# A change to a kernel

A Trainium2 kernel in raw Bass. Each change is traced through the code before it is run; then its result is given, and at the end why.

## The inputs

From the reference program:

~~~python
D_MODEL = 1024
BATCH = 1
SEQ = 256
DEPTH = 1
RET_WIDTH = D_MODEL
RET_HEADS = 8
RET_HEAD_DIM = RET_WIDTH // RET_HEADS
RET_CHUNK = 128
ROPE_BASE = 10000.0
LRU_WIDTH = D_MODEL
LRU_BLOCKS = 8
LRU_BLOCK_DIM = LRU_WIDTH // LRU_BLOCKS
LRU_C = 8.0
CONV_WIDTH = 4
MIX_WIDTH = RET_WIDTH + LRU_WIDTH
IN_SPLITS = (RET_WIDTH, 2 * RET_WIDTH, 3 * RET_WIDTH, 4 * RET_WIDTH, 4 * RET_WIDTH + LRU_WIDTH)
IN_WIDTH = 4 * RET_WIDTH + 2 * LRU_WIDTH
NORM_EPS = 1e-6
DEPTH_2 = 2
CTX_LEN = 256
GRID_W = 64
N_BRANCH = 3
BRANCH_W = D_MODEL // 2
HEAD_DIM = 64
ML_HEADS = 4
ML_HEAD_DIM = BRANCH_W // ML_HEADS
ML_CHUNK = 64
GQA_HEADS = BRANCH_W // HEAD_DIM
GQA_KV_HEADS = 2
GQA_GROUP = GQA_HEADS // GQA_KV_HEADS
NA_HEADS = BRANCH_W // HEAD_DIM
NA_WIN_R = 8
NA_WIN_C = 16
Q_BLOCK = 128
ROPE_THETA = 10000.0
FFN_DIM = ((8 * D_MODEL // 3 + 127) // 128) * 128
CONV_K = 3
EPS = 1e-6
IN_SPLITS_2 = tuple(sum(IN_SIZES[:i + 1]) for i in range(len(IN_SIZES) - 1))
def setup_inputs(seed=0):
    out = dict(first_inputs(seed))
    for name, value in second_inputs(seed + 1).items():
        if name != "x":
            out[name + "_2"] = value
    return out
def setup_inputs(seed=0):
    import zlib
    import numpy as np
    out = dict(_drawn_inputs(seed))
    spreads = {}
    factors = {'conv_b': 2.829,
     'gate_a_b': 34.225,
     'gate_x_b': 23.445,
     'g_post_ffn_2': 2.762,
     'g_ml_out_2': 3.097,
     'g_q_2': 8.0,
     'g_k_2': 8.0,
     'na_rpb_2': 25.557,
     'conv_b_2': 5.458}
    for name, (base, spread) in spreads.items():
        noise = np.random.default_rng([zlib.crc32(name.encode()), seed]).standard_normal(out[name].shape)
        drawn = base * np.exp(spread * noise) if base else spread * noise
        out[name] = jnp.asarray(drawn.astype(out[name].dtype))
    for name, factor in factors.items():
        out[name] = (out[name] * factor).astype(out[name].dtype)
    return out
~~~

## The kernel

This version passes the check below. Parts that the changes do not touch are left out, as marked.

~~~python
from contextlib import ExitStack
import numpy as np
import concourse.bass as bass
from concourse import mybir
F32 = mybir.dt.float32
F32R = mybir.dt.float32r
ACT = mybir.ActivationFunctionType
ALU = mybir.AluOpType
AX = mybir.AxisListType
P = 128
D = 1024
KD = D // P
T = 256
NT = T // P
TT = 2 * T
# ... lines 16 to 24 stand in the diff
MH = 4
AH = 8
HD = 64
BW = 512
FF = 2816
FB = FF // P
# ... lines 31 to 48 left out
TAT, NTAB = {}, 0
# ... lines 50 to 65 left out
def chunk(name, l, first, end, tiles=KD):
# ... lines 67 to 69 left out
    for first, end in ((KD, 2 * KD), (0, KD // 2), (KD // 2, KD)):
# ... lines 71 to 85 left out
NPIECES = len(stream())
FIRST_MERGE = stream().index(("w_in_2", 0, 9, 0))
LAST_OUT = stream().index(("w_out", 0, 0, KD // 2))
FIRST_GA = stream().index(("w_in_2", 0, 3, 0))
# ... lines 90 to 96 stand in the diff
        at += [FIRST_MERGE + first + 4 + 2 * i // 3 for i in range(6)]
    for c in range(FB // 2):
# ... lines 99 to 104 stand in the diff
    base = (nc.sbuf_base + 31) // 32 * 32
    KB = 1024
    def sb(name, shape, at, dt=F32):
        return nc.alloc_sbuf_tensor_at(name, shape, dt, offset=base + int(at))
    resid = [sb("resid_c", [P, NT, D], 0), sb("resid_x", [P, NT, D], 8 * KB)]
# ... lines 110 to 114 left out
    R = 96 * KB
    C = R + 88.0625 * KB
    decay = sb("decay", [P, HEADS, T], 0)
    xT_hi = sb("xT_hi", [P, KD, T], 16 * KB, F32R)
    xT_lo = sb("xT_lo", [P, KD, T], 24 * KB, F32R)
    gatew = sb("gatew", [P, 2, HEADS, P], 32 * KB)
    xc = sb("xc", [P, HEADS, T], 40 * KB)
    mix_hi = sb("mix_hi", [P, 2 * KD, T], R, F32R)
    mix_lo = sb("mix_lo", [P, 2 * KD, T], R + 16 * KB, F32R)
    lru_r = sb("lru_r", [P, HEADS, T], R)
    lru_i = sb("lru_i", [P, HEADS, T], R + 16 * KB)
    qT = sb("qT", [P, HEADS, T], R + 32 * KB)
# ... lines 127 to 140 stand in the diff
    o_mix = sb("o_mix", [P, 2 * NT, D], S)
    merged = sb("merged", [P, KD, TT], S)
    aq = sb("aq", [P, 2 * NT, BW], S)
    ak = sb("ak", [P, 2 * NT, P], S + 8 * KB)
    kdup = sb("kdup", [P, 2 * NT, 2 * P], S + 10 * KB)
# ... lines 146 to 173 left out
    at = [C]
# ... lines 175 to 180 left out
    tab = small("tab", [P, NTAB])
# ... lines 182 to 184 left out
    c_rows = small("c_rows", [P, 2, D])
    mod_w = small("mod_w", [P, MOD_SLOTS, D])
# ... lines 187 to 190 left out
    ss = small("ss", [P, 64])
    rs = small("rs", [P, 64])
    att = small("att", [P, 4, 4])
    eps = small("eps", [P, 1])
    rows_at = at[0]
    rows = small("rows", [P, 5, TT])
    gain_mix = sb("gain_mix", [P, 2, D], R + 56.0625 * KB)
    gain_ffn = sb("gain_ffn", [P, 2, D], rows_at)
    junk_mix = sb("junk_mix", [P, 4, COLS], R + 16 * KB)
    nqT_lo = [sb(f"nqT_lo{j}", [P, TT], rows_at + (4 + 2 * j) * KB if j < 3 else R + 38 * KB, F32R) for j in range(4)]
    diag = sb("diag", [P, 2 * NT, P], rows_at + 8 * KB)
# ... lines 202 to 207 stand in the diff
        return o_mix[:, t, :] if which == "mix" else o_ffn[t // 2][:, t % 2, :]
    def junk_of(which, t):
        return junk_mix[:, t, :] if which == "mix" else probT[:, t % 2, :]
    def tokens(x, k, xs):
        if x is mg_hi or x is mg_lo:
# ... lines 213 to 230 left out
        half = slice(h % 2 * HD, h % 2 * HD + HD)
# ... lines 232 to 235 left out
        half = slice(h % 2 * HD, h % 2 * HD + HD)
# ... lines 237 to 255 left out
    def V(name, i=0, n=1):
        return vec[:, VAT[name] + i:VAT[name] + i + n]
    bank = [es.enter_context(nc.psum_tensor(f"bank{b}", [P, 512], F32)) for b in range(8)]
    bank_filled = [es.enter_context(nc.semaphore(f"bank_filled{b}")) for b in range(8)]
    bank_drained = [es.enter_context(nc.semaphore(f"bank_drained{b}")) for b in range(8)]
    raw_loaded = [es.enter_context(nc.semaphore(f"raw_loaded{s}")) for s in range(RING)]
    hi_ready = es.enter_context(nc.semaphore("hi_ready"))
# ... lines 263 to 268 stand in the diff
    gatew_loaded = es.enter_context(nc.semaphore("gatew_loaded"))
    decay_loaded = es.enter_context(nc.semaphore("decay_loaded"))
    rowg_loaded = es.enter_context(nc.semaphore("rowg_loaded"))
    x_loaded = [es.enter_context(nc.semaphore(f"x_loaded{t}")) for t in range(NT)]
    ctx_loaded = es.enter_context(nc.semaphore("ctx_loaded"))
    gout_loaded = es.enter_context(nc.semaphore("gout_loaded"))
# ... lines 275 to 281 stand in the diff
            self.name, self.sem, self.n = name, es.enter_context(nc.semaphore(name)), 0
        def next(self, key):
            self.n += 1
            plan[(self.name, key)] = (self.name, self.n)
            return self.sem, 1
        def at(self, key):
            assert planning or (self.name, key) in plan, (self.name, key)
            name, n = plan.get((self.name, key), (self.name, 1))
            return by_name[name], n
# ... lines 291 to 297 left out
    conv_ready = Counter("conv_ready")
# ... lines 299 to 313 left out
    lru_a = Counter("lru_a")
# ... lines 315 to 329 left out
    ml_y = Counter("ml_y")
    c_ready = Counter("c_ready")
    neg_max = Counter("neg_max")
    post_ms = Counter("post_ms")
# ... lines 334 to 339 stand in the diff
    resid_ready = Counter("resid_ready")
    ret_hi = Counter("ret_hi")
    ret_root = Counter("ret_root")
# ... lines 343 to 346 left out
    xT_hi_ready = Counter("xT_hi_ready")
    xT_ready = Counter("xT_ready")
    xn_ready = Counter("xn_ready")
# ... lines 350 to 355 left out
    zo_ready = Counter("zo_ready")
    eps_ready = Counter("eps_ready")
    signals = (acol_ready, ak_raw, ak_ready, aq_ready, bias_used, conv_done, conv_mid, conv_ready, exp_done,
# ... lines 359 to 365 stand in the diff
    by_name.update({f"bank_drained{b}": bank_drained[b] for b in range(8)})
    uses = [0] * 8
    turn = {"rot": 0, "acc": 0, "gemm": 0, "side": 0, "ret": 0, "score": 0, "turned": 0, "out": 0}
    pools = {"rot": [0, 1, 2, 3, 4, 5], "acc": [6, 7], "gemm": [0, 1, 2, 3], "side": [4, 5], "ret": [4, 5, 6, 7],
# ... lines 370 to 372 left out
    def take(pe, key, pool="rot"):
        b = pools[pool][turn[pool] % len(pools[pool])]
        turn[pool] += 1
        if uses[b]:
            pe.wait_ge(bank_drained[b], uses[b])
        uses[b] += 1
        plan[("bank", key)] = b, uses[b]
        return bank[b]
# ... lines 381 to 385 left out
    def psum(key):
        return bank[plan.get(("bank", key), (0, 1))[0]]
    def filled_at(key):
        kind, b, n, _ = plan.get(("filled", key), ("bank", 0, 1, 0))
        return bank_filled[b] if kind == "bank" else piece_used, n
    def drained_at(key):
        b, n = plan.get(("bank", key), (0, 1))
        return bank_drained[b], n
    def ffn_lag(l):
        last = l == LAYERS - 1
        return int(last), lambda c: slice(T * (c % 2), T * (c % 2) + T) if last else slice(0, TT)
    class Beside:
        def __init__(self, steps, every=1, skip=0):
            self.steps, self.every, self.n = steps, every, -skip
        def slot(self):
            self.n += 1
            if self.n > 0 and int(self.n / self.every) > int((self.n - 1) / self.every):
                next(self.steps, None)
        def finish(self):
            for _ in self.steps:
                pass
    class Steps:
# ... lines 408 to 410 left out
        def next(self):
            return self.tell(self.chain, self.chain.n)
        def tell(self, counter, key):
            inc = counter.next(key)
            self.at = counter.name, counter.n
            return inc
        def drain(self, key):
            b, n = plan.get(("bank", key), (0, 1))
            self.at = f"bank_drained{b}", n
            return bank_drained[b], 1
        def last(self):
            return by_name[self.at[0]], self.at[1]
        def mark(self, counter, key):
            plan[(counter.name, key)] = self.at
    A, W = Steps("act_chain"), Steps("dve_chain")
# ... lines 426 to 432 stand in the diff
            for p in range(NPIECES):
                s = p % RING
                if p >= RING:
# ... lines 436 to 453 stand in the diff
            def split_lo(i, s, first):
                pool.wait_ge(hi_ready, i * RING + s + 1)
                if not first:
                    pool.wait_ge(piece_used, (i - 1) * RING + s + 1)
                nc.gpsimd.tensor_tensor(w_lo[:, s, 0, :], w_raw[:, s, 0:COLS], w_hi[:, s, 0, :].bitcast(F32),
                                        ALU.subtract).then_inc(lo0_ready, 1)
# ... lines 460 to 465 left out
        def _(pe):
            def gemm(banks, tiles, x_hi, x_lo, weights_stationary, beside=None, inputs=None,
# ... lines 468 to 475 left out
                for some, of in order:
                    for p in some:
# ... lines 478 to 485 left out
                        for key, subs in of:
# ... lines 487 to 501 left out
                            elif p == n - 1 and closes:
                                mm.then_inc(*filled(key))
                                b, count = plan[("filled", key)][1:3]
# ... lines 505 to 512 left out
            def gemm_T(key, xs, x_hi, x_lo, n=4, tiles=KD, **more):
                gemm(blocks_T(key, n, None, xs), tiles, x_hi, x_lo, True, **more)
            def gemm_tok(key, tts, x_hi, x_lo, tiles=KD, cols=COLS, at=0, **more):
                per = 512 // cols
                banks = []
                for g in range(len(tts) // per):
# ... lines 519 to 528 stand in the diff
                        mm = pe.transpose(ps[:, j * T + t * P:j * T + (t + 1) * P],
                                          xn1[:, t, (2 * g + j) * P:(2 * g + j + 1) * P], ident)
                mm.then_inc(*filled(("xT", g)))
            xs = slice(0, T)
# ... lines 533 to 542 stand in the diff
                ps = take(pe, ("rs", h), "ret")
                pe.matmul(ps[:, 0:T], kT[:, h, 0:P], qT[:, h, :], start=True, stop=True)
                mm = pe.matmul(ps[:, T:T + P], kT[:, h, P:T], qT[:, h, P:T], start=True, stop=True)
                mm.then_inc(*filled(("rs", h)))
            def ret_out(h):
                pe.wait_ge(*drained_at(("rs", h)))
# ... lines 549 to 575 left out
            def gemm_by_groups(banks, l, which):
# ... lines 577 to 579 left out
                for gi, of in enumerate(groups(l, which)):
                    a, b = of[0] * P, (of[-1] + 1) * P
                    for p in range(n):
# ... lines 583 to 590 left out
                        for key, pool_, subs, stationary in banks:
# ... lines 592 to 612 left out
                            elif done:
                                mm.then_inc(*filled(key))
                                if gi == 0:
                                    b_, count = plan[("filled", key)][1:3]
# ... lines 617 to 647 left out
            def out_last():
                at = pieces[0]
                for t in range(NT):
                    for c in range(2):
# ... lines 652 to 669 left out
                        else:
                            mm.then_inc(*filled(key))
                            b, count = plan[("filled", key)][1:3]
                            plan[("filled", key)] = ("bank", b, count, at + 1)
            early = Beside(retention_early(), RET_EVERY, 0)
# ... lines 675 to 685 stand in the diff
            early.finish()
            for c in (10, 11):
                gemm_tok(("in", c), [0, 1], xT_hi, xT_lo, beside=late)
            for c in range(2):
                gemm_tok(("out", c), [0, 1], mix_hi, mix_lo, beside=late, first_k=KD, closes=False,
                         inputs=None if c else lambda p: lru_y.at(KP * p + KP - 1))
            late.finish()
            for c in range(2):
                if c == 1:
                    norm_T(0, "mix", 0, "ret")
                gemm_tok(("out", c), [0, 1], mix_hi, mix_lo, tiles=4, opens=False, closes=False,
                         inputs=None if c else lambda p: drained_at(("ry", KP * p + KP - 1)))
# ... lines 698 to 708 left out
            for l in range(LAYERS):
# ... lines 710 to 732 left out
                def attention(kind, v_, prob):
# ... lines 734 to 738 left out
                    def a_scores(h, t):
                        n, cols = keys(t), slice(t * P, (t + 1) * P)
# ... lines 741 to 783 left out
                first = [((("kv", l), g), "acc", [(slice(j * T, (j + 1) * T), slice(0, T),
# ... lines 785 to 881 left out
                gemm_by_groups([(key, "acc" if g < 2 and not last else "rot", subs, True) for g, (key, subs) in enumerate(up)], l, "ffn")
# ... lines 883 to 891 left out
        def _(act):
            a = nc.scalar
            def split_hi(upto):
                while hi_done[0] < min(upto, NPIECES):
                    p = hi_done[0]
                    act.wait_ge(raw_loaded[p % RING], 16 * (p // RING + 1))
                    if p >= RING:
                        act.wait_ge(piece_used, p - RING + 1)
                    a.activation(w_hi[:, p % RING].rearrange("p k n -> p (k n)"), w_raw[:, p % RING, :],
                                 ACT.Copy).then_inc(hi_ready, 1)
# ... lines 902 to 933 stand in the diff
                for g in range(2):
# ... lines 935 to 949 stand in the diff
                    ahead(key)
                    act.wait_ge(*filled_at(key))
                    b = 4 * (c - 6) + 2 * g
                    a.activation(glT[:, b:b + 2, :], psum(key)[:].rearrange("p (b t) -> p b t", b=2), ACT.Silu)\
                        .then_inc(*A.drain(key))
            def tok(c, dst, func):
                half = slice(0, COLS) if c < 6 else slice(COLS, D)
                for g in range(2):
                    key = (("in", c), g)
                    ahead(key)
                    act.wait_ge(*filled_at(key))
                    a.activation(dst[:, g, half], psum(key)[:], func).then_inc(*A.drain(key))
            def ret_sqrt(h):
                ahead(("ro", h))
                act.wait_ge(*ret_var.at(h))
                a.activation(bnst[:, h % 2, 6:8], bnst[:, 2 + h % 2, 0:2], ACT.Sqrt).then_inc(*A.tell(ret_root, h))
            def ret_mix(h):
                ahead(("ry", h))
                act.wait_ge(*filled_at(("ry", h)))
                a.activation(mix_hi[:, h, :], psum(("ry", h))[:, 0:T], ACT.Copy).then_inc(*A.tell(ret_hi, h))
            def lru_mix(n):
                act.wait_ge(*lru_gated.at(n))
# ... lines 972 to 978 stand in the diff
                act.wait_ge(*lru_ix.at(n))
                a.activation(xc[:, n, :], lru_r[:, n, :], ACT.Exp, scale=lam[:, 1, n:n + 1]).then_inc(*A.tell(lru_e2, n))
                if n % 4 == 3:
                    split_hi(20 + n // 4)
            act.wait_ge(*A.last())
            for n in range(HEADS):
                a.activation(lru_r[:, n, :], lru_r[:, n, :], ACT.Exp, scale=lam[:, 0, n:n + 1]).then_inc(*A.tell(lru_a, n))
            tok(4, v1, ACT.Copy)
            act.wait_ge(*lru_clamped.at(0))
            a.activation(xc[:], xc[:], ACT.Sqrt, bias=1.0).then_inc(*A.tell(lru_mult, 0))
# ... lines 989 to 998 left out
            ret_mix(2)
            silu_T(7)
            ret_mix(3)
# ... lines 1002 to 1007 stand in the diff
            tok(11, sg, ACT.Silu)
            ret_sqrt(6)
            ret_mix(4)
            ret_sqrt(7)
            ret_mix(5)
            act.wait_ge(*drained_at(("rs", HEADS - 1)))
            act.dma_start(resid[0][:], ctx_in).then_inc(ctx_loaded, 16)
# ... lines 1015 to 1018 left out
            for t in range(NT):
                a.activation(sg[:, t, :], resid[0][:, t, :], ACT.Square, accum_out=ss[:, 56 + t:57 + t]).then_inc(*A.next())
# ... lines 1021 to 1097 left out
            for l in range(LAYERS):
# ... lines 1099 to 1254 left out
                def merge(b, beside=None):
                    per = 512 // nq
                    def gates(half):
                        def gate(g, key):
                            if b == 0:
                                if half == 0 and g == 0:
                                    act.wait_ge(*filled_at(("mh", l, MH - 1, 1, len(q_tts) // 2 - 1)))
                                dst = merged[:, 4 * half + g * per:4 * half + (g + 1) * per, t0:TT]
                            else:
                                if half:
                                    act.wait_ge(*gate_used.at((l, b, 0, g)))
                                elif b == 2:
                                    act.wait_ge(*gate_used.at((l, 1, 1, g)))
                                dst = ptmp[:, g * per:(g + 1) * per, t0:TT]
                            a.activation(dst, psum(key)[:].rearrange("p (b t) -> p b t", b=per), ACT.Tanh, scale=0.5)\
                                .then_inc(*A.drain(key))
                        slots([(("zg", l, b, half), g) for g in range(4 // per)], gate, beside=beside)
# ... lines 1272 to 1292 left out
                def merged_halves(half):
                    for k in range(4 * half, 4 * half + 4):
                        ahead((("br", l, 2, half), 4 // (512 // nq) - 1))
                        act.wait_ge(*merged_sum.at((l, half)))
                        dst = tokens(hT_hi, k, slice(t0, TT)) if half else mg_hi[:, k, t0:TT]
                        src = by_half(merged, k, t0) if half else merged[:, k, t0:TT]
# ... lines 1299 to 1306 left out
                for c in range(FB // 2 + lag):
                    if c < FB // 2:
                        for g in range(4 // per):
# ... lines 1310 to 1314 left out
                            for j in range(per):
                                q = g * per + j
                                blk = 2 * c + q % 2 + (FB if q >= 2 else 0)
                                a.activation(conv[:, q, conv_cols(c)], psum(key)[:, j * nq:(j + 1) * nq], ACT.Identity,
                                             scale=V(f"ffn_w{l}", 2 * FB + blk), bias=V(f"ffn_b{l}", blk))\
# ... lines 1320 to 1331 left out
        def _(dve):
            v = nc.vector
            lo_done = [0]
            def split_lo(upto):
                while lo_done[0] < min(upto, NPIECES):
                    p = lo_done[0]
                    dve.wait_ge(hi_ready, p + 1)
                    v.tensor_tensor(w_lo[:, p % RING, 1, :], w_raw[:, p % RING, COLS:KP * COLS],
                                    w_hi[:, p % RING, 1, :].bitcast(F32), ALU.subtract).then_inc(lo1_ready, 1)
                    lo_done[0] += 1
            def ahead(key, more=0):
# ... lines 1343 to 1359 stand in the diff
            dve.wait_ge(*W.last())
            v.tensor_tensor(lam[:, 2, :], lam[:, 2, :], lam[:, 3, :], ALU.add).then_inc(*W.next())
            dve.wait_ge(*W.last())
            v.tensor_scalar(lam[:, 0, :], lam[:, 2, :], -8.0, None, ALU.mult).then_inc(*W.next())
            v.tensor_scalar(lam[:, 1, :], lam[:, 2, :], -16.0, None, ALU.mult).then_inc(*W.tell(lam_scaled, 0))
            after = mod_after()
            def modulations():
                for m in range(LAYERS * MOD_BLOCKS):
# ... lines 1368 to 1378 stand in the diff
                        mm.then_inc(*(W.next() if s < sets - 1 else (mod_used, 1)))
                        yield
            mods = modulations()
            def mod_ops(n):
                for _ in range(n):
                    next(mods, None)
            def mod_bias(l, j0, j1, sets, done):
                dve.wait_ge(mod_used, done)
                b = V(f"b_mod{l}", j0, j1 - j0).unsqueeze(2).to_broadcast([P, j1 - j0, sets])
# ... lines 1388 to 1414 stand in the diff
                dve.wait_ge(*filled_at(key))
                ps = psum(key)
                if h >= 2:
                    ahead(("ro", h - 2))
                    dve.wait_ge(*filled_at(("ro", h - 2)))
                v.tensor_tensor(sT[:, h % 2, 0:T], ps[:, 0:T], decay[:, h, :], ALU.mult).then_inc(*W.next())
                v.tensor_tensor(sT[:, h % 2, T:T + P], ps[:, T:T + P], decay[:, h, 0:P], ALU.mult).then_inc(*W.drain(key))
            def ret_stats(h):
                key = ("ro", h)
                ahead(key)
                dve.wait_ge(*filled_at(key))
# ... lines 1426 to 1452 left out
            def ret_lo(h):
                ahead(("ry", h))
                dve.wait_ge(*ret_hi.at(h))
                v.tensor_tensor(mix_lo[:, h, :], psum(("ry", h))[:, 0:T], mix_hi[:, h, :].bitcast(F32), ALU.subtract)\
                    .then_inc(*W.drain(("ry", h)))
# ... lines 1458 to 1460 left out
            def lru_input(n):
                ahead(("gate", n))
                dve.wait_ge(*drained_at(("gate", n)))
                v.tensor_tensor(lru_i[:, n, :], lru_i[:, n, :], xc[:, n, :], ALU.mult).then_inc(*W.tell(lru_ix, n))
            def lru_gating(n):
                ahead((("in", 6 + n // 4), n % 4 // 2))
                dve.wait_ge(*drained_at((("in", 6 + n // 4), n % 4 // 2)))
                v.tensor_tensor(xc[:, n, :], xc[:, n, :], glT[:, n, :], ALU.mult).then_inc(*W.tell(lru_gated, n))
            def lru_lo(n):
# ... lines 1470 to 1496 stand in the diff
            for n in range(4, HEADS):
                lru_input(n)
            mod_ops(2)
            split_lo(21)
            dve.wait_ge(*lru_e2.at(HEADS - 1))
            v.tensor_scalar(xc[:], xc[:], 1.0, -1.0, ALU.min, ALU.mult).then_inc(*W.tell(lru_clamped, 0))
# ... lines 1503 to 1535 stand in the diff
            ret_gate(3)
# ... lines 1537 to 1542 stand in the diff
            for n in range(4, HEADS):
                lru_lo(n)
            split_lo(36)
# ... lines 1546 to 1551 stand in the diff
            split_lo(41)
            mod_ops(2)
            rotated(9, kT, k_ready, 2)
            split_lo(44)
# ... lines 1556 to 1699 left out
            for l in range(LAYERS):
# ... lines 1701 to 2074 left out
                for c in range(FB // 2 + lag):
                    for g in range(4 // per if c < FB // 2 else 0):
# ... lines 2077 to 2081 left out
                        for tap in (0, 2):
                            if tap == 2:
                                dve.wait_ge(*W.last())
                            for j in range(per):
# ... lines 2086 to 2089 left out
                                src, dst = (ps[:, :, 0:T - 1], cv[:, :, 1:T]) if tap == 0 else (ps[:, :, 1:T], cv[:, :, 0:T - 1])
# ... lines 2091 to 2108 left out
def pieces_of(w, cols):
    w = np.asarray(w)
    cols = np.asarray(cols)
    block = np.where(cols >= 0, w[:, np.maximum(cols, 0)], np.zeros((), w.dtype))
    return block.reshape(-1, KP, P, COLS).transpose(0, 2, 1, 3).reshape(-1, P, KP * COLS)
def chunk_columns(name, c):
    r = np.arange
    if name == "w_in":
        first = [8, 9, 0, 2, 4, 6, 10, 11, 1, 3, 5, 7][c]
        return r(first * COLS, (first + 1) * COLS)
    if name == "w_in_2":
# ... lines 2120 to 2124 left out
        if c == 0:
            gates = np.full(256, -1)
# ... lines 2127 to 2129 left out
        if c < 9:
            first = [None, aq, mq, mk, mv, mo, nq + BW, nq + 2 * BW, nq][c]
# ... lines 2132 to 2172 left out
def shape_tables():
# ... lines 2174 to 2182 left out
    half = HD // 2
    inv = (10000.0 ** (-np.arange(0, half, 2) / half)).astype(np.float32)
    sign = np.concatenate([-np.ones(16), np.ones(16)] * 2)
    for n in range(NT):
        tok = n * P + i
        r = ((tok // GRID).astype(np.float32)[:, None] * inv).astype(np.float64)
        c = ((tok % GRID).astype(np.float32)[:, None] * inv).astype(np.float64)
        ang = np.concatenate([r, r, c, c], axis=1)
        t[:, TAT["rope_cos"] + n * HD:TAT["rope_cos"] + (n + 1) * HD] = np.cos(ang)
# ... lines 2192 to 2198 stand in the diff
    return t.astype(np.float32), rot.astype(np.float32), decay.astype(np.float32)
def window_bias(rpb):
    rpb = np.asarray(rpb)
    p = np.arange(P)
# ... lines 2203 to 2208 left out
def kernel(**inputs):
# ... lines 2210 to 2212 left out
    tab, rot, decay = shape_tables()
# ... lines 2214 to 2246 left out
~~~

## The check

Each version is built for the chip and then run in the instruction-level simulator with its race detector on. The run must end, and the outputs must be finite and agree with the reference within bounds. A version can fail by a data race, a semaphore race, a deadlock, NaN or inf, wrong values, a read of memory that it has not written, or a refusal by the build. The simulator fills memory that was never written with NaN and refuses most reads of bytes that still belong to an earlier tile.

## Change 1, to the kernel above

~~~diff
--- before.py
+++ after.py
@@ -16,9 +16,9 @@
 COLS = 512
 KP = 2
 RING = 4
-RET_EVERY, RET_SKIP, GA_EVERY, ML_EVERY, NA_EVERY, NA_SKIP, GA_SKIP = 4, 2, 1, 1, 2, 8, 6
+RET_EVERY, RET_SKIP, GA_EVERY, ML_EVERY, NA_EVERY, NA_SKIP, GA_SKIP, GATE_EVERY = 4, 2, 1, 1, 2, 8, 6, 2
 MOD_BLOCKS = 6 * D // P
-MOD_SLOTS = 2
+MOD_SLOTS, EARLY_MODS, EARLY_SLOTS = 2, 16, 4
 BOTH_MODS = 2 * KD
 EPS = 1e-6
 HEADS = 8
@@ -90,7 +90,7 @@
 FIRST_DOWN = stream().index(("w_down", 0, 0, 0))
 FIRST_UP = stream().index(("w_up", 0, 0, 0))
 def mod_after():
-    at = [3, 3, 8, 10, 12, 15, 20, 21, 23, 26, 28, 36, 37, 41, 42, 46]
+    at = [5, 6, 7, 9, 12, 15, 18, 21, 24, 27, 30, 34, 37, 40, 42, 44]
     at += [FIRST_GA + 7 + 3 * i // 4 for i in range(8)]
     at += [FIRST_MERGE + 4, FIRST_MERGE + 6]
     for first in (4, 12, 18, 24, 30):
@@ -99,6 +99,12 @@
         at += [FIRST_UP + 4 * c + 5 + i for i in range(2 if c < 4 else 4)]
     at += [FIRST_DOWN + 4 + i for i in range(4)]
     return at
+def mod_place(m):
+    if m < EARLY_MODS:
+        return m % EARLY_SLOTS, m // EARLY_SLOTS + 1, m - EARLY_SLOTS if m >= EARLY_SLOTS else None
+    n = m - EARLY_MODS
+    slot = n % MOD_SLOTS
+    return slot, EARLY_MODS // EARLY_SLOTS + n // MOD_SLOTS + 1, m - MOD_SLOTS if n >= MOD_SLOTS else m - EARLY_SLOTS
 def build(nc, wst, mods_in, c_in, x_in, ctx_in, vec_in, tab_in, rot_in, decay_in, gatew_in, rowg_in, gout_in, bias_in, out, plan,
           planning):
     es = ExitStack()
@@ -127,14 +133,12 @@
     kT = sb("kT", [P, HEADS, T], R + 40 * KB)
     v1 = sb("v1", [P, NT, D], R + 48 * KB)
     sg = sb("sg", [P, NT, D], R + 56 * KB)
-    xlT = sb("xlT", [P, HEADS, T + 3], R + 64 * KB)
     glT = sb("glT", [P, HEADS, T], R + 73 * KB)
     rot = sb("rot", [P, 2, T], R + 81 * KB)
     rot_tmp = sb("rot_tmp", [P, 2, T], R + 83 * KB)
     sT = sb("sT", [P, 2, 3 * P], R + 85 * KB)
     xn1 = sb("xn1", [P, NT, D], R + 32 * KB)
-    xt_tmp = sb("xt_tmp", [P, KD, T], R + 48 * KB)
-    onrm = sb("onrm", [P, 2, T], R + 68 * KB)
+    mod_w3 = sb("mod_w3", [P, D], R + 68 * KB)
     gout_row = sb("gout_row", [P, D], R + 64 * KB)
     S = R
     ntmp_low = sb("ntmp_low", [P, 4, TT], S)
@@ -202,6 +206,9 @@
     conv = sb("conv", [P, 4, TT], rows_at)
     lam = sb("lam", [P, 4, HEADS], rows_at)
     bnst = sb("bnst", [P, 4, 8], rows_at + 128)
+    onrm = sb("onrm", [P, 2, T], rows_at + 1 * KB)
+    mod_w2 = sb("mod_w2", [P, D], rows_at + 4 * KB)
+    mod_slot = [mod_w[:, 0, :], mod_w[:, 1, :], mod_w2[:], mod_w3[:]]
     junk_rows = sb("junk_rows", [P, D], rows_at)
     ident = tab[:, TAT["ident"]:TAT["ident"] + P]
     def o_of(which, t):
@@ -263,6 +270,7 @@
     lo0_ready = es.enter_context(nc.semaphore("lo0_ready"))
     lo1_ready = es.enter_context(nc.semaphore("lo1_ready"))
     piece_used = es.enter_context(nc.semaphore("piece_used"))
+    ident_loaded = es.enter_context(nc.semaphore("ident_loaded"))
     tab_loaded = es.enter_context(nc.semaphore("tab_loaded"))
     vec_loaded = es.enter_context(nc.semaphore("vec_loaded"))
     rot_loaded = es.enter_context(nc.semaphore("rot_loaded"))
@@ -275,7 +283,7 @@
     bias_loaded = [es.enter_context(nc.semaphore(f"bias_loaded{s}")) for s in range(BIAS_SLOTS)]
     out_stored = es.enter_context(nc.semaphore("out_stored"))
     c_loaded = es.enter_context(nc.semaphore("c_loaded"))
-    mod_loaded = [es.enter_context(nc.semaphore(f"mod_loaded{s}")) for s in range(MOD_SLOTS)]
+    mod_loaded = [es.enter_context(nc.semaphore(f"mod_loaded{s}")) for s in range(EARLY_SLOTS)]
     mod_used = es.enter_context(nc.semaphore("mod_used"))
     class Counter:
         def __init__(self, name):
@@ -334,6 +342,9 @@
     post_root = Counter("post_root")
     probT_used = Counter("probT_used")
     qk_hi = Counter("qk_hi")
+    square_ready = Counter("square_ready")
+    swapped = Counter("swapped")
+    taps_begun = Counter("taps_begun")
     q_ready = Counter("q_ready")
     qk_root = Counter("qk_root")
     qk_ss = Counter("qk_ss")
@@ -359,7 +370,7 @@
                fT_hi_ready, fT_ready, ffn_prod, ffn_silu, floor_ready, gate_used, h1_ready, hT_hi_ready, hT_ready,
                hT_tmp_ready, k_ready, lam_ready, lam_scaled, log_ready, lru_a, lru_clamped, lru_e2, lru_gated, lru_hi,
                lru_ix, lru_mult, lru_y, merged_hi, merged_ready, merged_sum, ml_e, ml_exp, ml_root, ml_ss, ml_w_ready,
-               ml_y, c_ready, neg_max, post_ms, post_root, probT_used, qk_hi, q_ready,
+               ml_y, c_ready, neg_max, post_ms, post_root, probT_used, qk_hi, square_ready, swapped, taps_begun, q_ready,
                qk_root, qk_ss, resid_ready, ret_hi, ret_root, ret_var, ret_y, root_ready, rows_ready, xT_hi_ready,
                xT_ready, xn_ready, diag_ready, yT_hi_ready, yT_ready, gcol_ready, gain_ready, stat_ready, zo_ready, eps_ready)
     by_name = {c.name: c.sem for c in signals}
@@ -426,7 +437,8 @@
     with nc.Block() as block:
         @block.sync
         def _(sp):
-            sp.dma_start(tab[:], tab_in).then_inc(tab_loaded, 16)
+            sp.dma_start(resid[1][:, 1, :], x_in[:, 1, :]).then_inc(x_loaded[1], 16)
+            sp.dma_start(tab[:, 0:P], tab_in[:, 0:P]).then_inc(ident_loaded, 16)
             sp.dma_start(vec[:], vec_in).then_inc(vec_loaded, 16)
             after = mod_after()
             m = 0
@@ -436,18 +448,21 @@
                     sp.wait_ge(lo0_ready, p - RING + 1)
                     sp.wait_ge(lo1_ready, p - RING + 1)
                 sp.dma_start(w_raw[:, s, :], wst[p]).then_inc(raw_loaded[s], 16)
-                if p == RING - 1:
+                if p == RING:
+                    sp.dma_start(c_rows[:], c_in).then_inc(c_loaded, 16)
+                if p == RING + 2:
                     sp.dma_start(rot[:], rot_in).then_inc(rot_loaded, 16)
-                    sp.dma_start(c_rows[:], c_in).then_inc(c_loaded, 16)
+                    sp.dma_start(tab[:, P:NTAB], tab_in[:, P:NTAB]).then_inc(tab_loaded, 16)
                 if p == 2 * RING - 1:
                     sp.dma_start(gatew[:], gatew_in).then_inc(gatew_loaded, 16)
                 if p == 4 * RING - 1:
                     sp.dma_start(decay[:], decay_in).then_inc(decay_loaded, 16)
                     sp.dma_start(rowg[:], rowg_in).then_inc(rowg_loaded, 16)
                 while m < len(after) and after[m] <= p:
-                    if m >= MOD_SLOTS:
-                        sp.wait_ge(mod_used, m - MOD_SLOTS + 1)
-                    sp.dma_start(mod_w[:, m % MOD_SLOTS, :], mods_in[m]).then_inc(mod_loaded[m % MOD_SLOTS], 16)
+                    slot, _, earlier = mod_place(m)
+                    if earlier is not None:
+                        sp.wait_ge(mod_used, earlier + 1)
+                    sp.dma_start(mod_slot[slot], mods_in[m]).then_inc(mod_loaded[slot], 16)
                     m += 1
         @block.gpsimd
         def _(pool):
@@ -519,10 +534,9 @@
                     banks.append(((key, g), [(slice(j * cols, (j + 1) * cols), slice(at, at + cols),
                                               slice(tts[g * per + j] * P, (tts[g * per + j] + 1) * P)) for j in range(per)]))
                 gemm(banks, tiles, x_hi, x_lo, False, **more)
-            pe.wait_ge(tab_loaded, 16)
-            for t in range(NT):
-                pe.wait_ge(*xn_ready.at(("b1", t)))
+            pe.wait_ge(ident_loaded, 16)
             for g in range(KD // 2):
+                pe.wait_ge(*xn_ready.at(("b1", g // 2)))
                 ps = take(pe, ("xT", g))
                 for j in range(2):
                     for t in range(NT):
@@ -533,10 +547,14 @@
             def gate(n):
                 pe.wait_ge(*conv_ready.at(n))
                 pe.wait_ge(gatew_loaded, 16)
-                ps = take(pe, ("gate", n))
+                ps = take(pe, ("gate", n), "acc")
                 pe.matmul(ps[:, 0:T], gatew[:, 0, n, :], xc[:, n, :], start=True, stop=True)
                 mm = pe.matmul(ps[:, T:2 * T], gatew[:, 1, n, :], xc[:, n, :], start=True, stop=True)
                 mm.then_inc(*filled(("gate", n)))
+            def gates(first, end):
+                for n in range(first, end):
+                    gate(n)
+                    yield
             def ret_scores(h):
                 pe.wait_ge(*q_ready.at(h // 2))
                 pe.wait_ge(*k_ready.at(h // 2))
@@ -675,11 +693,12 @@
             late = Beside(retention_late(), RET_EVERY, RET_SKIP)
             gemm_T(("in", 0), xs, xT_hi, xT_lo, inputs=xT_ready.at)
             gemm_T(("in", 1), xs, xT_hi, xT_lo)
-            for c in (2, 3):
-                gemm_T(("in", c), xs, xT_hi, xT_lo)
-                for n in range(4 * (c - 2), 4 * (c - 1)):
-                    gate(n)
-            gemm_tok(("in", 4), [0, 1], xT_hi, xT_lo)
+            gemm_T(("in", 2), xs, xT_hi, xT_lo)
+            first_gates, last_gates = Beside(gates(0, 4), GATE_EVERY), Beside(gates(4, HEADS), GATE_EVERY)
+            gemm_T(("in", 3), xs, xT_hi, xT_lo, beside=first_gates)
+            first_gates.finish()
+            gemm_tok(("in", 4), [0, 1], xT_hi, xT_lo, beside=last_gates)
+            last_gates.finish()
             gemm_tok(("in", 5), [0, 1], xT_hi, xT_lo, beside=early)
             for c in (6, 7, 8, 9):
                 gemm_T(("in", c), xs, xT_hi, xT_lo, beside=early)
@@ -902,32 +921,29 @@
                     hi_done[0] += 1
             def ahead(key):
                 split_hi(plan.get(("filled", key), (0, 0, 0, 0))[3] + RING - 1)
-            for t in range(NT):
-                act.dma_start(resid[1][:, t, :], x_in[:, t, :]).then_inc(x_loaded[t], 16)
-            for t in range(NT):
-                act.wait_ge(x_loaded[t], 16)
-                a.activation(xn1[:, t, :], resid[1][:, t, :], ACT.Square, accum_out=ss[:, t:t + 1]).then_inc(*A.next())
+            act.dma_start(resid[1][:, 0, :], x_in[:, 0, :]).then_inc(x_loaded[0], 16)
             act.wait_ge(*eps_ready.at(0))
+            a.activation(rs[:, 60:61], eps[:], ACT.Sqrt).then_inc(*A.next())
+            act.wait_ge(x_loaded[0], 16)
+            a.activation(xn1[:, 0, :], resid[1][:, 0, :], ACT.Square, accum_out=ss[:, 0:1]).then_inc(*A.next())
             act.wait_ge(*A.last())
+            act.wait_ge(*square_ready.at(0))
             a.activation(rs[:, 0:2], ss[:, 0:2], ACT.Sqrt, scale=1.0 / D, bias=eps[:]).then_inc(*A.tell(root_ready, "b1"))
             act.wait_ge(vec_loaded, 16)
             for g in range(KD // 2):
-                ahead(("xT", g))
+                split_hi(g + 1)
                 act.wait_ge(*filled_at(("xT", g)))
                 ps = psum(("xT", g))
                 for j in range(2):
                     k = 2 * g + j
-                    a.activation(xt_tmp[:, k, :], ps[:, j * T:(j + 1) * T], ACT.Copy, scale=V("norm_in_g", k))\
-                        .then_inc(*(A.drain(("xT", g)) if j else A.next()))
-                act.wait_ge(*A.last())
-                a.activation(xT_hi[:, 2 * g:2 * g + 2, :], xt_tmp[:, 2 * g:2 * g + 2, :], ACT.Copy)\
-                    .then_inc(*A.tell(xT_hi_ready, g))
-            split_hi(RING)
+                    a.activation(xT_hi[:, k, :], ps[:, j * T:(j + 1) * T], ACT.Copy, scale=V("norm_in_g", k))\
+                        .then_inc(*(A.tell(xT_hi_ready, g) if j else A.next()))
             a.activation(lam[:, 0, :], V("lambda", 0, HEADS), ACT.Abs).then_inc(*A.next())
             act.wait_ge(*A.last())
             a.activation(lam[:, 1, :], lam[:, 0, :], ACT.Exp, scale=-1.0).then_inc(*A.next())
             act.wait_ge(*A.last())
             a.activation(lam[:, 2, :], lam[:, 1, :], ACT.Ln, bias=1.0).then_inc(*A.tell(lam_ready, 0))
+            split_hi(RING + 1)
             act.wait_ge(c_loaded, 16)
             a.activation(c_rows[:], c_rows[:], ACT.Silu).then_inc(*A.tell(c_ready, 0))
             def lru_in(c):
@@ -935,15 +951,25 @@
                     key = (("in", c), g)
                     ahead(key)
                     act.wait_ge(*filled_at(key))
-                    b = 4 * c + 2 * g
-                    a.activation(xlT[:, b:b + 2, 3:T + 3], psum(key)[:].rearrange("p (b t) -> p b t", b=2), ACT.Copy)\
-                        .then_inc(*A.drain(key))
+                    for j in range(2):
+                        n = 4 * c + 2 * g + j
+                        a.activation(xc[:, n, :], psum(key)[:, j * T:(j + 1) * T], ACT.Identity, scale=V("conv_w", 24 + n),
+                                     bias=V("conv_b", n)).then_inc(*(A.tell(taps_begun, n // 2) if j else A.next()))
             def lru_gate(n):
                 key = ("gate", n)
                 ahead(key)
                 act.wait_ge(*filled_at(key))
                 a.activation(lru_r[:, n, :], psum(key)[:, 0:T], ACT.Sigmoid, bias=V("gate_a_b", n)).then_inc(*A.next())
                 a.activation(lru_i[:, n, :], psum(key)[:, T:2 * T], ACT.Sigmoid, bias=V("gate_x_b", n)).then_inc(*A.drain(key))
+            def swap(c, dst, i):
+                for g in range(2):
+                    key = (("in", c), g)
+                    ahead(key)
+                    act.wait_ge(*filled_at(key))
+                    b = 2 * (i + g)
+                    ps = psum(key)[:].rearrange("p (b t) -> p b t", b=2)
+                    a.activation(dst[0:HD, b:b + 2, :], ps[HD:P, :, :], ACT.Copy).then_inc(*A.next())
+                    a.activation(dst[HD:P, b:b + 2, :], ps[0:HD, :, :], ACT.Copy).then_inc(*A.tell(swapped, key))
             def silu_T(c):
                 for g in range(2):
                     key = (("in", c), g)
@@ -972,7 +998,11 @@
                 a.activation(mix_hi[:, HEADS + n, :], xc[:, n, :], ACT.Copy).then_inc(*A.tell(lru_hi, n))
             lru_in(0)
             lru_in(1)
-            for n in range(HEADS):
+            swap(2, qT, 0)
+            for n in range(4):
+                lru_gate(n)
+            swap(3, kT, 0)
+            for n in range(4, HEADS):
                 lru_gate(n)
             act.wait_ge(*lam_scaled.at(0))
             for n in range(HEADS):
@@ -1002,6 +1032,8 @@
             for n in range(4, HEADS):
                 lru_mix(n)
             act.dma_start(gout_row[:], gout_in).then_inc(gout_loaded, 16)
+            swap(8, qT, 2)
+            swap(9, kT, 2)
             tok(10, v1, ACT.Copy)
             ret_sqrt(4)
             ret_sqrt(5)
@@ -1343,17 +1375,27 @@
                 split_lo(plan.get(("filled", key), (0, 0, 0, 0))[3] + RING - 1 + more)
             v.memset(zero[:], 0.0).then_inc(*W.next())
             v.memset(eps[:], EPS).then_inc(*W.tell(eps_ready, 0))
-            v.memset(xlT[:, :, 0:3], 0.0).then_inc(*W.next())
+            dve.wait_ge(x_loaded[1], 16)
+            v.scalar_tensor_tensor(xn1[:, 1, :], resid[1][:, 1, :], 1.0, resid[1][:, 1, :], ALU.mult, ALU.mult,
+                                   accum_out=ss[:, 1:2]).then_inc(*W.tell(square_ready, 0))
             dve.wait_ge(*root_ready.at("b1"))
             v.reciprocal(rs[:, 2:4], rs[:, 0:2]).then_inc(*W.next())
             dve.wait_ge(*W.last())
-            for t in range(NT):
-                v.tensor_scalar(xn1[:, t, :], resid[1][:, t, :], rs[:, 2 + t:3 + t], None, ALU.mult)\
-                    .then_inc(*W.tell(xn_ready, ("b1", t)))
+            for half in range(2):
+                cols = slice(half * COLS, (half + 1) * COLS)
+                for t in range(NT):
+                    v.tensor_scalar(xn1[:, t, cols], resid[1][:, t, cols], rs[:, 2 + t:3 + t], None, ALU.mult)\
+                        .then_inc(*(W.tell(xn_ready, ("b1", half)) if t == NT - 1 else W.next()))
             for g in range(KD // 2):
+                split_lo(g)
                 dve.wait_ge(*xT_hi_ready.at(g))
-                v.tensor_tensor(xT_lo[:, 2 * g:2 * g + 2, :], xt_tmp[:, 2 * g:2 * g + 2, :],
-                                xT_hi[:, 2 * g:2 * g + 2, :].bitcast(F32), ALU.subtract).then_inc(*W.tell(xT_ready, g))
+                ps = psum(("xT", g))
+                for j in range(2):
+                    k = 2 * g + j
+                    v.scalar_tensor_tensor(xT_lo[:, k, :], ps[:, j * T:(j + 1) * T], V("norm_in_g", k),
+                                           xT_hi[:, k, :].bitcast(F32), ALU.mult, ALU.subtract)\
+                        .then_inc(*(W.drain(("xT", g)) if j else W.next()))
+                W.mark(xT_ready, g)
             split_lo(RING)
             dve.wait_ge(*lam_ready.at(0))
             v.tensor_scalar(lam[:, 3, :], V("lambda", 0, HEADS), -1.0, 0.0, ALU.mult, ALU.max).then_inc(*W.next())
@@ -1368,11 +1410,12 @@
                     l, j = divmod(m, MOD_BLOCKS)
                     sets = 2 if l == 0 or j < BOTH_MODS else 1
                     split_lo(after[m] - 1)
-                    dve.wait_ge(mod_loaded[m % MOD_SLOTS], 16 * (m // MOD_SLOTS + 1))
+                    slot, count, _ = mod_place(m)
+                    dve.wait_ge(mod_loaded[slot], 16 * count)
                     if m:
                         dve.wait_ge(mod_used, m)
                     for s in range(sets):
-                        w = mod_w[:, m % MOD_SLOTS, :]
+                        w = mod_slot[slot]
                         product = w if s == sets - 1 else junk_nv[:] if m in range(16, 24) else junk_rows[:] if m in range(24, 56) else probT[:].rearrange("p a t -> p (a t)")
                         mm = v.scalar_tensor_tensor(product, w, 1.0, c_rows[:, s, :], ALU.mult, ALU.mult,
                                                     accum_out=modT[:, l, j, s:s + 1])
@@ -1388,27 +1431,29 @@
                 v.tensor_tensor(modT[:, l, j0:j1, 0:sets], modT[:, l, j0:j1, 0:sets], b, ALU.add).then_inc(*W.next())
             def rotate(key, dst, b, rotated, tk):
                 ahead(key)
-                dve.wait_ge(*filled_at(key))
+                dve.wait_ge(*swapped.at(key))
                 dve.wait_ge(rot_loaded, 16)
                 ps = psum(key)[:].rearrange("p (b t) -> p b t", b=2)
-                for half in (slice(0, HD), slice(HD, P)):
-                    src = slice(HD, P) if half.start == 0 else slice(0, HD)
-                    v.tensor_tensor(rot_tmp[half, :, :], ps[src, :, :], rot[src, 1, :].unsqueeze(1).to_broadcast([HD, 2, T]), ALU.mult)\
-                        .then_inc(*W.next())
-                v.tensor_tensor(dst[:, b:b + 2, :], ps, rot[:, 0, :].unsqueeze(1).to_broadcast([P, 2, T]), ALU.mult)\
-                    .then_inc(*W.drain(key))
+                v.tensor_tensor(rot_tmp[:], ps, rot[:, 0, :].unsqueeze(1).to_broadcast([P, 2, T]), ALU.mult).then_inc(*W.drain(key))
+                v.tensor_tensor(dst[:, b:b + 2, :], dst[:, b:b + 2, :], rot[:, 1, :].unsqueeze(1).to_broadcast([P, 2, T]), ALU.mult)\
+                    .then_inc(*W.next())
                 dve.wait_ge(*W.last())
                 v.tensor_tensor(dst[:, b:b + 2, :], dst[:, b:b + 2, :], rot_tmp[:], ALU.add).then_inc(*W.tell(rotated, tk))
                 dve.wait_ge(*W.last())
-            def conv_block(n):
-                ahead((("in", n // 4), n % 4 // 2))
-                dve.wait_ge(*drained_at((("in", n // 4), n % 4 // 2)))
-                v.tensor_scalar(xc[:, n, :], xlT[:, n, 0:T], V("conv_w", n), V("conv_b", n), ALU.mult, ALU.add)\
-                    .then_inc(*W.next())
-                for j in range(1, 4):
-                    dve.wait_ge(*W.last())
-                    v.scalar_tensor_tensor(xc[:, n, :], xlT[:, n, j:j + T], V("conv_w", 8 * j + n), xc[:, n, :],
-                                           ALU.mult, ALU.add).then_inc(*(W.tell(conv_ready, n) if j == 3 else W.next()))
+            def conv_pair(i):
+                key = (("in", i // 2), i % 2)
+                ahead(key)
+                dve.wait_ge(*taps_begun.at(i))
+                for j in range(3):
+                    if j:
+                        dve.wait_ge(*W.last())
+                    late = 3 - j
+                    for n in (2 * i, 2 * i + 1):
+                        ps = psum(key)[:, n % 2 * T:n % 2 * T + T - late]
+                        v.scalar_tensor_tensor(xc[:, n, late:T], ps, V("conv_w", 8 * j + n), xc[:, n, late:T], ALU.mult, ALU.add)\
+                            .then_inc(*(W.drain(key) if j == 2 and n % 2 else W.next()))
+                for n in (2 * i, 2 * i + 1):
+                    W.mark(conv_ready, n)
             def ret_decay(h):
                 key = ("rs", h)
                 ahead(key)
@@ -1470,27 +1515,28 @@
                 dve.wait_ge(*lru_hi.at(n))
                 v.tensor_tensor(mix_lo[:, HEADS + n, :], xc[:, n, :], mix_hi[:, HEADS + n, :].bitcast(F32), ALU.subtract)\
                     .then_inc(*W.tell(lru_y, n))
+            def lru_scan(n):
+                dve.wait_ge(*lru_a.at(n))
+                v.tensor_tensor_scan(xc[:, n, :], lru_r[:, n, :], lru_i[:, n, :], 0.0, ALU.mult, ALU.add).then_inc(*W.next())
             split_lo(RING + 1)
             dve.wait_ge(*c_ready.at(0))
             mod_ops(2)
             split_lo(6)
+            for i in range(2):
+                conv_pair(i)
+                split_lo(8 + i)
             mod_ops(2)
-            for n in range(4):
-                conv_block(n)
-                if n:
-                    split_lo(7 + n)
-            mod_ops(2)
-            for n in range(4, HEADS):
-                conv_block(n)
-                if n > 4:
-                    split_lo(7 + n)
+            split_lo(10)
+            for i in range(2, 4):
+                conv_pair(i)
+                split_lo(9 + i)
             mod_ops(2)
             rotated(2, qT, q_ready, 0)
+            split_lo(15)
+            mod_ops(2)
             split_lo(16)
             for n in range(4):
                 lru_input(n)
-            mod_ops(2)
-            split_lo(17)
             mod_ops(2)
             rotated(3, kT, k_ready, 0)
             split_lo(20)
@@ -1503,33 +1549,35 @@
             split_lo(22)
             mod_ops(2)
             split_lo(23)
-            dve.wait_ge(*lru_a.at(HEADS - 1))
+            mod_ops(1)
+            split_lo(24)
+            dve.wait_ge(decay_loaded, 16)
+            ret_decay(0)
             dve.wait_ge(*lru_mult.at(0))
             v.tensor_tensor(lru_i[:], lru_i[:], xc[:], ALU.mult).then_inc(*W.next())
             dve.wait_ge(*W.last())
-            split_lo(24)
-            for n in range(HEADS):
-                v.tensor_tensor_scan(xc[:, n, :], lru_r[:, n, :], lru_i[:, n, :], 0.0, ALU.mult, ALU.add).then_inc(*W.next())
-                if n == 3:
-                    split_lo(25)
-            dve.wait_ge(*W.last())
-            dve.wait_ge(decay_loaded, 16)
-            ret_decay(0)
-            mod_ops(2)
             ret_decay(1)
             ret_norm(0)
+            for n in range(3):
+                lru_scan(n)
             for g in range(2):
                 ahead((("in", 5), g))
                 dve.wait_ge(*drained_at((("in", 5), g)))
             ret_gate(0)
             ret_decay(2)
+            lru_scan(3)
             ret_norm(1)
             ret_gate(1)
             ret_lo(0)
+            lru_scan(4)
             ret_decay(3)
+            lru_scan(5)
             ret_norm(2)
             ret_gate(2)
             ret_lo(1)
+            for n in (6, 7):
+                lru_scan(n)
+            dve.wait_ge(*W.last())
             for n in range(4):
                 lru_gating(n)
             ret_norm(3)
@@ -1537,6 +1585,7 @@
             ret_lo(2)
             for n in range(4):
                 lru_lo(n)
+            mod_ops(1)
             ret_lo(3)
             for n in range(4, HEADS):
                 lru_gating(n)
@@ -1546,6 +1595,7 @@
             mod_ops(2)
             split_lo(37)
             mod_ops(2)
+            split_lo(38)
             rotated(8, qT, q_ready, 2)
             split_lo(40)
             mod_ops(2)
@@ -2192,7 +2242,7 @@
         t[:, TAT["rope_sin"] + n * HD:TAT["rope_sin"] + (n + 1) * HD] = np.sin(ang) * sign
     inv = (10000.0 ** (-np.arange(0, P, 2) / P)).astype(np.float32)
     ang = (inv[:, None] * np.arange(T, dtype=np.float32)[None, :]).astype(np.float64)
-    rot = np.stack([np.concatenate([np.cos(ang)] * 2), np.concatenate([np.sin(ang), -np.sin(ang)])], axis=1)
+    rot = np.stack([np.concatenate([np.cos(ang)] * 2), np.concatenate([-np.sin(ang), np.sin(ang)])], axis=1)
     log_g = np.log1p(-np.exp2(-5.0 - np.arange(HEADS)))
     rel = np.arange(T)[None, :] - i[:, None]
     decay = np.where(rel[:, None, :] >= 0, np.exp(np.maximum(rel, 0)[:, None, :] * log_g[None, :, None]), 0) * P ** -0.5
~~~

### Trace

1. The diff in order.
   - Constants: GATE_EVERY, EARLY_MODS=16, EARLY_SLOTS=4. `mod_after` gets new early entries, and `mod_place` gives slot, load count and earlier user.
   - Buffers: xlT and xt_tmp go. mod_w3 is at R+68 KB, onrm at rows_at+1 KB, mod_w2 at rows_at+4 KB.
   - Semaphores: ident_loaded, four mod_loaded, and counters square_ready, swapped, taps_begun.
   - sync: x half 1, ident and tab are split, c_rows moves to p=4, and rot and the rest of tab to p=6.
   - PE: transposes wait by column half. Gates use pool "acc" beside gemms 3 and 4.
   - ACT: xT_hi straight from PSUM, last conv tap into xc, `swap`.
   - DVE: squares for t=1, xT_lo from PSUM, `conv_pair`, new `rotate`, scans interleaved, and mod_ops calls moved. The host flips the sign order of rot.

2. Norm start. Does ACT's Sqrt read ss[:,1] unwritten? DVE writes it with `W.tell(square_ready, 0)`, and ACT waits on that and on A.last for ss[:,0]. xn1 columns 0:512 of both t precede `xn_ready ("b1", 0)`. PE g=0,1 reads blocks 0..3 and g=2,3 reads blocks 4..7 after half 1. This closes.

3. xT. ACT writes xT_hi[2g], then xT_hi[2g+1] with `tell(xT_hi_ready, g)`. DVE waits, reads the same bank, and drains it on j=1, so the two engines never meet in that bank. `W.mark(xT_ready, g)` stores that drain, and by_name includes bank_drained. The STT has one PSUM tensor input, which the Trainium skill allows on VectorE. V is loaded, because ACT waited on vec_loaded before the counter. This closes.

4. Convolution. ACT writes xc = w3·x + b with index 24+n. DVE j=0 adds w0·x[0:253] to xc[3:256], and j=2 adds to xc[1:256]. These match the old offsets j into a row padded by 3. W.last separates taps, and taps_begun separates ACT from DVE on the bank. This closes.

5. Rotation. The old low half was ps[64:128]·rot[64:128,1] = -sin. Now dst[0:64] holds ps[64:128] and is multiplied by rot[0:64,1] = -sin. The high half gives +sin. DVE waits `swapped` before reading the bank and qT. qT shares bytes with xn1, whose PE reads end before gemm 2 fills. This closes, with the body of `rotated` left out.

6. Gates. Banks 6 and 7: gate 2 waits for gate 0's drain by ACT, which comes after swap(2), and swap(2) needs only gemm 2, already complete in PE order. Gates 4..7 need conv_pair(2) and conv_pair(3), issued on DVE before anything that waits for them. This closes.

7. mod_place. m=0..3 go to slots 0..3 at count 1 with no wait. m=15 goes to slot 3 at count 4, earlier 11. m=16 goes to slot 0, count 5, earlier 12, and m=17 to slot 1, count 5, earlier 13. m=18 goes to slot 0, count 6, earlier 16. Every reuse waits `mod_used` for the slot's last user. mod_w2 ends at rows_at+8 KB, clear of lam, bnst and onrm (1..3 KB). mod_w3 is 68..72 KB, between gout_row and glT. This closes on the printed allocations.

8. tab. PE waits only for ident, and the rest of tab has tab_loaded. Waits for it, and the order of TAT, stand in left-out lines, so this stays open.

9. How much does `mod_ops` advance? `yield` stands inside `for s in range(sets)`, so each next is one set. For m<16 there are two sets, hence `mod_ops(2)` is one m.
   Before the change, the calls up to `split_lo(44)` are: after c_ready, after split_lo(6), between the conv halves, before rotated(2), two before rotated(3), after lru_input, after split_lo(22), after ret_decay(0), around split_lo(37) twice, after split_lo(40), after split_lo(41). That is 13 (m=0..12).
   The old `after` agrees: m=6 at 20 and m=7 at 21, near split_lo(21) and split_lo(22).

10. After the change: after c_ready (0), between conv pairs (1), before rotated(2) (2), after split_lo(15) (3), before rotated(3) (4), after lru_input (5), after split_lo(22) (6), mod_ops(1) twice (7), around split_lo(37) (8, 9), after split_lo(40) (10), after split_lo(41) (11). That is 12. Three calls went and calls worth two came, so from here DVE is one whole m behind.

11. Can left-out calls absorb this? They are unchanged. `mod_bias` does `dve.wait_ge(mod_used, done)` on DVE itself, and only DVE increments mod_used. The input of w_in_2 needs the first modulations, 16 of them by BOTH_MODS and EARLY_MODS.
    Could the old code have issued a spare 17th call before that bias? m=16 runs `split_lo(FIRST_GA + 6)`, which waits for hi_ready of piece FIRST_GA+5. ACT makes that only after piece_used reaches FIRST_GA+2, so w_in_2 pieces must already have been multiplied, and those need the biased modulations. A spare call would have stopped the old kernel, so the left-out calls before the bias supply exactly three m.
    With 12 before them, mod_used reaches 15. The wait for 16 stands on the queue that alone would issue m=15.

12. Consequence. DVE waits for good, PE gets no input for w_in_2, and ACT and sync stop too. The `done` argument and the left-out calls are not printed, so the count is inferred from the old kernel having passed.

13. Weighing. Data paths, banks and slots close. The open item is the tab wait. The fault with the strongest support is the modulation count, one short at the first bias, which holds on every schedule. The forecast is a hang.

Verdict before the run: it deadlocks (chance of passing: 27 in 100).

### Result

The version deadlocked.

~~~text
DeadlockException: Deadlock detected!
simulate(): machine quiescent with 18 timeline(s) still parked — deadlock:
  core 0 I-13419: parked on SemWait { wait: SyncWait { sync_type: semaphore, id: 112, ant_name: Some("bank_drained4"), wait_mode: sem_ge_imm, wait_value: Some(8), wait_reg: None }, receive_overhead_ns: 8 }
  core 0 I-16495: parked on SemWait { wait: SyncWait { sync_type: semaphore, id: 147, ant_name: Some("mod_used"), wait_mode: sem_ge_imm, wait_value: Some(16), wait_reg: None }, receive_overhead_ns: 7 }
[cut]
~~~

## Trying a fix

Steps 9 to 12 found it. The printed line `wait: mod_used, wait_value: Some(16)` fits the bias wait behind only fifteen modulations; `bank_drained4` at 8 is likely downstream, and the message is cut. The repair supplies one more two-set modulation before the left-out calls.

~~~diff
--- before.py
+++ after.py
@@ -1601,5 +1601,5 @@
             mod_ops(2)
             split_lo(41)
-            mod_ops(2)
+            mod_ops(4)
             rotated(9, kT, k_ready, 2)
             split_lo(44)
~~~

Thirteen modulations then precede the left-out calls, as before the change. The added m=12 uses slot 0 at count 4, loaded at p=37 after `mod_used` reaches 9; the preceding `split_lo(41)` already requires piece 40, so the wait can end. The three left-out modulations reach 16. Risks are the first run of m=15 in `mod_w3`, whose later users are partly unprinted, and a missing tab wait or race that the hang hid. Chance of passing: 66 in 100.

The patched version passed the check.

The patched version passed the check, which bears out the missing modulation; it was not run on a chip. The patch cures the fault, writes no new wait (it only lets the generator issue one more modulation, with that modulation's own waits, before the bias wait), and keeps the rest of the change. It gives up one gap: m=11 and m=12 now run back to back before `rotated(9, kT, k_ready, 2)`. The call after `split_lo(37)` could likely carry the extra pair instead, untested. That "the three left-out modulations reach 16" is inferred from unprinted lines.

## Why change 1 failed

The deciding rule comes from the code: before a bias wait, the calls on that queue must have issued every increment that the wait counts. Before the change, the printed calls together with the left-out ones supplied them all. A chip would hang too, because VectorE's queue is strict FIFO and the Trainium skill's page on debugging hangs lists unsatisfiable semaphore waits as a cause (not run on a chip).

The trace in hindsight. The forecast was right, by the real cause. Steps 9 and 10 decided it, and the recount gives the same figures.

Step 11 rested on left-out calls. It inferred exactly three more m before the bias from the old kernel having passed. The parked wait and the passing repair, which adds exactly one m, agree with that. The value 15 for `mod_used` at the stop is inferred, as the message prints only the wanted value.

Step 8's open doubt about waits on `tab_loaded` is settled for the simulator: the patched version keeps the split load of `tab` unchanged. What steps 2 to 7 closed on data, banks and slots also stands in the patched version. The trace named no second fault, and the run showed none.

To carry over. When calls that advance a shared generator are removed, added or split, total the yields they consume, in units of yields per item, up to the next wait on the semaphore that only those items increment. Compare that total with the old code's where the remaining calls are unchanged.
